# A change to a kernel

A Trainium2 kernel in raw Bass. Each change is traced through the code before it is run; then its result is given, and at the end why.

## The inputs

From the reference program:

~~~python
D_MODEL = 1024
BATCH = 1
SEQ = 1024
DEPTH = 1
N_HEADS = 8
QK_NOPE_DIM = 64
QK_ROPE_DIM = 32
QK_DIM = QK_NOPE_DIM + QK_ROPE_DIM
V_DIM = 64
Q_LORA = 256
KV_LORA = 256
ROPE_THETA = 10000.0
Q_BLOCK = 128
F_GROUPS = 4
F_GROUP_DIM = 128
F_DIM = F_GROUPS * F_GROUP_DIM
N_BRANCH = 2
IN_DIM = Q_LORA + KV_LORA + QK_ROPE_DIM + F_DIM + N_BRANCH * D_MODEL
SPLITS = (Q_LORA, Q_LORA + KV_LORA, Q_LORA + KV_LORA + QK_ROPE_DIM, Q_LORA + KV_LORA + QK_ROPE_DIM + F_DIM)
PEER_HEADS = 8
PEER_NKEYS = 128
PEER_EXPERTS = PEER_NKEYS * PEER_NKEYS
PEER_QDIM = 256
PEER_HALF = PEER_QDIM // 2
PEER_TOPK = 16
PEER_CHUNK = 128
DN_ALPHA = (2.0 * DEPTH) ** 0.25
DN_BETA = (8.0 * DEPTH) ** -0.25
LN_EPS = 1e-5
RMS_EPS = 1e-6
kernel_name = "hybrid_mla_fnet_peer_deepnorm_encoder"
_drawn_inputs = setup_inputs
def setup_inputs(seed: int = 0) -> dict:
    key = jax.random.key(seed)
    ks = jax.random.split(key, 24)
    f32 = jnp.float32
    def nrm(k, shape, scale):
        return jax.random.normal(k, shape, f32) * scale
    L = DEPTH
    return {
        'x': nrm(ks[0], (BATCH, SEQ, D_MODEL), 1.0),
        'ln0_g': 1.0 + nrm(ks[1], (D_MODEL,), 0.02),
        'ln0_b': nrm(ks[2], (D_MODEL,), 0.02),
        'w_in': nrm(ks[3], (L, D_MODEL, IN_DIM), D_MODEL ** -0.5),
        'b_in': nrm(ks[4], (L, IN_DIM), 0.02),
        'q_norm_g': 1.0 + nrm(ks[5], (L, Q_LORA), 0.02),
        'kv_norm_g': 1.0 + nrm(ks[6], (L, KV_LORA), 0.02),
        'w_uq': nrm(ks[7], (L, Q_LORA, N_HEADS * QK_DIM), Q_LORA ** -0.5),
        'w_uk': nrm(ks[8], (L, KV_LORA, N_HEADS * QK_NOPE_DIM), KV_LORA ** -0.5),
        'w_uv': nrm(ks[9], (L, KV_LORA, N_HEADS * V_DIM), DN_BETA * KV_LORA ** -0.5),
        'w_o_attn': nrm(ks[10], (L, N_HEADS * V_DIM, D_MODEL), (N_HEADS * V_DIM) ** -0.5),
        'w_fourier': nrm(ks[11], (L, F_DIM, D_MODEL), DN_BETA * F_DIM ** -0.5),
        'w_out': nrm(ks[12], (L, D_MODEL, D_MODEL), DN_BETA * D_MODEL ** -0.5),
        'b_out': nrm(ks[13], (L, D_MODEL), 0.02),
        'ln1_g': 1.0 + nrm(ks[14], (L, D_MODEL), 0.02),
        'ln1_b': nrm(ks[15], (L, D_MODEL), 0.02),
        'peer_w_q': nrm(ks[16], (L, D_MODEL, PEER_HEADS * PEER_QDIM), D_MODEL ** -0.5),
        'peer_keys': nrm(ks[17], (L, PEER_HEADS, 2, PEER_NKEYS, PEER_HALF), PEER_HALF ** -0.5),
        'peer_w_u': nrm(ks[18], (L, PEER_EXPERTS, D_MODEL), D_MODEL ** -0.5),
        'peer_w_v': nrm(ks[19], (L, PEER_EXPERTS, D_MODEL), DN_BETA),
        'ln2_g': 1.0 + nrm(ks[20], (L, D_MODEL), 0.02),
        'ln2_b': nrm(ks[21], (L, D_MODEL), 0.02),
    }
def setup_inputs(seed=0):
    import zlib
    import numpy as np
    out = dict(_drawn_inputs(seed))
    spreads = {}
    factors = {'b_in': 3.416, 'q_norm_g': 8.0, 'kv_norm_g': 8.0, 'ln2_g': 2.958, 'ln2_b': 2.748}
    for name, (base, spread) in spreads.items():
        noise = np.random.default_rng([zlib.crc32(name.encode()), seed]).standard_normal(out[name].shape)
        drawn = base * np.exp(spread * noise) if base else spread * noise
        out[name] = __import__('jax').numpy.asarray(drawn.astype(out[name].dtype))
    for name, factor in factors.items():
        out[name] = (out[name] * factor).astype(out[name].dtype)
    return out
~~~

## The kernel

This version passes the check below. Parts that the changes do not touch are left out, as marked.

~~~python
import math
from contextlib import ExitStack
import concourse.bass as bass
import numpy as np
from concourse import mybir
D = 1024
S = 1024
H, NOPE, ROPE, VD = 8, 64, 32, 64
QK = NOPE + ROPE
LORA = 256
FG, FD = 4, 128
PH, NK, HALF, TOPK = 8, 128, 128, 16
P = 128
ALPHA = 2.0 ** 0.25
LN_EPS, RMS_EPS = 1e-5, 1e-6
KD = D // P
TT = S // P
TILES = 2
GROUP = TILES * P
GROUPS = S // GROUP
SLOTS = PH * TOPK
# ... lines 22 to 34 stand in the diff
A0, A_PERIOD = 0, 5
M0, M_PERIOD = 85, 6
O0 = 133
# ... lines 38 to 43 left out
HAND1 = SLOTS - AHEAD - LEAD
HAND0 = STEPS - AHEAD - LEAD
assert T0 + T_PERIOD + IDS + 3 < HAND0 and T_PERIOD <= PSLOTS // 2 and T0 + PH * T_PERIOD <= STEPS
# ... lines 47 to 53 stand in the diff
    with ctx:
        def sb(name, shape, dt=fp32):
            return ctx.enter_context(nc.sbuf_tensor(name, shape, dt))
        def sem(name):
            return ctx.enter_context(nc.semaphore(name))
        hres_d = nc.dram_tensor("hres_spill", [S, D], fp32).ap()
        hT_d = nc.dram_tensor("hT_spill", [P, KD, S], fp32).ap()
        cqT_d = nc.dram_tensor("cqT_spill", [P, 2, S], fp32).ap()
        yT_d = nc.dram_tensor("yT_spill", [P, FG, S], fp32).ap()
        KT = sb("KT", [P, H, S])
        V = sb("V", [P, TT, H * VD])
        rows = sb("rows", [P, NU + NV, D])
        u_rows, v_rows = rows[:, 0:NU, :], rows[:, NU:NU + NV, :]
        wring = sb("wring", [P, NW, D])
        S2 = sb("S2", [P, TILES, 2 * PH, NK])
        hh = sb("hh", [P, 2 * TILES, D])
        h1_front, h1_peer = hh[:, 0:TILES, :], hh[:, TILES:2 * TILES, :]
        hT_g = sb("hT_g", [P, KD, GROUP])
        av = sb("av", [P, NAV, D])
        ln = sb("ln", [P, 4, D])
        keysT = sb("keysT", [P, 2 * PH, NK])
        yo = sb("yo", [P, 2, D])
        yT_g = yo[:, 0, :].rearrange("p (g t) -> p g t", g=FG)
        oT = yo[:, 1, :].rearrange("p (c t) -> p c t", c=4)
        cqT_g = sb("cqT_g", [P, 2, GROUP])
        o_sb = sb("o_sb", [P, H * VD])
        ybuf = sb("ybuf", [P, D])
# ... lines 81 to 85 left out
        bg = sb("bg", [P, 2, KD])
# ... lines 87 to 94 left out
        iota16 = sb("iota16", [P, TOPK])
# ... lines 96 to 98 left out
        dots = sb("dots", [P, 2, BATCH])
        act_out = sb("act_out", [P, 2, BATCH])
        coef = sb("coef", [P, 2, BATCH])
# ... lines 102 to 109 stand in the diff
        rq = small[:, 21:25]
        gqk = small[:, 25:29].rearrange("p (a b) -> p a b", b=2)
        bz = small[:, 29:33]
        bkr = small[:, 33:34]
        s2_flat = S2[:, :, :, :].rearrange("p t c n -> p t (c n)")
        probs, probsT = s2_flat[:, 0, 0:S], s2_flat[:, 0, S:2 * S]
        mT = s2_flat[:, 0, :].rearrange("p (c t) -> p c t", c=KD)
# ... lines 117 to 127 stand in the diff
        w_uv_sb = ln[:, 1, :].rearrange("p (k n) -> p k n", k=2)
        ln0 = KT[:, 0:3, :]
        h_t = KT[:, 3:5, :]
# ... lines 131 to 134 left out
        cqT_all = V[:, 4:8, :].rearrange("p a b -> p (a b)").rearrange("p (c t) -> p c t", c=2)
        ckvT_all = keysT[:, :, :].rearrange("p a b -> p (a b)").rearrange("p (c t) -> p c t", c=2)
        rope_all = yo[:, 0, :]
# ... lines 138 to 144 stand in the diff
        fA, fB = ps("fA", 1024), ps("fB", 1024)
        mB = ps("mB", 1024)
# ... lines 147 to 166 stand in the diff
        q_in, hT_in, yT_in, hres_in = (sem(n) for n in ("q_in", "hT_in", "yT_in", "hres_in"))
        w_in_s = [sem(f"w_landed{i}") for i in range(NW)]
        w_free = sem("w_free")
        q_ps, q_nope, q_rope, scores_ps, row_max, probs_sb, probsT_ps, probsT_sb, pv_ps = (
            sem(n) for n in ("q_ps", "q_nope", "q_rope", "scores_ps", "row_max", "probs_sb", "probsT_ps",
                             "probsT_sb", "pv_ps"))
        o_done, oT_ps, oT_sb = (sem(n) for n in ("o_done", "oT_ps", "oT_sb"))
        gates_sb, m_done = sem("gates_sb"), sem("m_done")
        var1, std1, h1_done, h1T_ps, h1T_sb = (
            sem(n) for n in ("var1", "std1", "h1_done", "h1T_ps", "h1T_sb"))
        qc_sb, s_ps, s_sb = (sem(n) for n in ("qc_sb", "s_ps", "s_sb"))
        gmax_done, gexp_done = sem("gmax_done"), sem("gexp_done")
        handed, h1_handed = sem("handed"), sem("h1_handed")
        u_in = [sem(f"u_landed{i}") for i in range(NU)]
        v_in = [sem(f"v_landed{i}") for i in range(NV)]
        u_free, scaled, y_read = sem("u_free"), sem("scaled"), sem("y_read")
        act_done, coef_done = sem("act_done"), sem("coef_done")
        av_free, yT_sb, y_ps = (sem(n) for n in ("av_free", "yT_sb", "y_ps"))
        var2, std2, out_ready, stored = (sem(n) for n in ("var2", "std2", "out_ready", "stored"))
        block = ctx.enter_context(nc.Block())
        def tok(t):
            return slice(t * P, (t + 1) * P)
# ... lines 189 to 201 left out
        def _(sp):
            def load(dst, src, s):
                sp.dma_start(dst, src).then_inc(s, 16)
            load(ident[:, :], ident_in, consts_in)
            load(x_t[:, 0, :], x[tok(0), :], x_in[0])
            for j in range(3):
                load(ln0[:, j, :], lnp[j:j + 1, :].to_broadcast([P, D]), ln0_in)
            load(blat, b_lat[0:1, :].to_broadcast([P, 512]), ln0_in)
# ... lines 210 to 222 stand in the diff
            sp.wait_ge(h0_done, TT)
            load(keys_sb, peer_keys.rearrange("c n d -> n c d"), keys_in)
            def stream(g):
                for c in range(CHUNKS):
                    sp.wait_ge(w_free, g * CHUNKS + c + 1)
                    n = 512 if c < WM0 else D
                    load(wring[:, c % NW, 0:n], wstream[c, :, 0:n], w_in_s[c % NW])
            sp.wait_ge(z_ps, 2 * FG)
            for g in range(GROUPS):
                stream(g)
        @block.gpsimd
        def _(pool):
            pool.wait_ge(ln0_in, 64)
            for i in range(TT):
# ... lines 237 to 241 left out
                nc.gpsimd.tensor_tensor(hres_t[:, i % 2, :], hres_t[:, i % 2, :], ln0[:, 2, :], ALU.add).then_inc(hres_sum, 1)
# ... lines 243 to 245 left out
            def gather_u(g, i):
# ... lines 247 to 251 left out
                pool.indirect_dma_start(
                    u_rows[:, ring(g, i, NU), :], None, peer_u,
                    bass.IndirectOffsetOnAxis(ap=ids_peer[:, t, s:s + 1], axis=0)).then_inc(u_in[ring(g, i, NU)], 16)
            def gather_v(g, i):
# ... lines 256 to 258 left out
                pool.indirect_dma_start(
                    v_rows[:, ring(g, i, NV), :], None, peer_v,
                    bass.IndirectOffsetOnAxis(ap=ids_peer[:, t, s:s + 1], axis=0)).then_inc(v_in[ring(g, i, NV)], 16)
# ... lines 262 to 272 left out
        def _(pe):
            mm = nc.tensor.matmul
# ... lines 275 to 279 left out
            for i in range(TT + 1):
# ... lines 281 to 295 left out
                if i < TT:
# ... lines 297 to 301 left out
                    for k in range(KD):
                        last = mm(m0[:, :], hT_all[:, k, tok(i)], w_lat_sb[:, k, :], start=k == 0, stop=k == KD - 1)
                    last.then_inc(lat_ps, 1)
            pe.wait_ge(w_z_in, 32)
            for n in range(2 * FG):
                g, half = divmod(n, 2)
                if positive(n - 3):
                    pe.wait_ge(z_sb, n - 3)
                for k in range(KD):
                    last = mm(banks[n % 4], w_z_sb[:, k, g * FD:(g + 1) * FD], hT_all[:, k, half * 512:(half + 1) * 512],
# ... lines 312 to 316 left out
            for half in range(2):
                for k in range(KD):
# ... lines 319 to 333 stand in the diff
                pair, half = divmod(n, 2)
                if positive(n - 1):
                    pe.wait_ge(k_sb, n - 1)
                for k in range(2):
                    last = mm((m0, m1)[n % 2][:, :], w_uk_sb[:, k, tok(pair)], ckvT_all[:, k, half * 512:(half + 1) * 512],
# ... lines 339 to 341 left out
            for i in range(TT):
                if positive(i - 1):
                    pe.wait_ge(v_sb, i - 1)
                for k in range(2):
                    last = mm((m0, m1)[i % 2][:, :], ckvT_all[:, k, tok(i)], w_uv_sb[:, k, :], start=k == 0, stop=k == 1)
# ... lines 347 to 349 left out
            for b in range(4):
                if positive(b - 1):
                    pe.wait_ge(keys_sbuf, b - 1)
                for j in range(4):
# ... lines 354 to 366 stand in the diff
            def front(g, m):
                for u in range(TILES * H):
                    a = A0 + A_PERIOD * u
                    qt, h = divmod(u, H)
                    if m == a and qt == 0:
# ... lines 372 to 385 left out
                        for k in range(2):
                            last = mm(m0[:, 0:GROUP], wring[:, (c0 + k) % NW, o:o + P], cqT_g[:, k, :],
# ... lines 388 to 432 left out
                for dc in range(KD):
                    a = M0 + M_PERIOD * dc
                    gb, yb = banks[dc % 2], banks[2 + dc % 2]
                    for j in range(2):
                        if m == a + 2 * j:
                            if dc == 0 and j == 0:
                                pe.wait_ge(hT_in, 16 + 16 * (g + 1))
# ... lines 440 to 470 left out
                for t in range(TILES):
                    if m == L0 + 4 + 4 * t:
                        pe.wait_ge(h1_done, g * TILES + t + 1)
                        for k in range(KD):
                            last = tr((fA, fB)[t][:, tok(k)], h1_front[:, t, tok(k)])
                        last.then_inc(h1T_ps, 1)
                for qc in range(2 * PH):
                    a = K0 + K_PERIOD * qc
                    if m == a:
# ... lines 480 to 487 left out
                        for k in range(KD):
                            last = mm(m0[:, (qc % 2) * GROUP:(qc % 2 + 1) * GROUP], w[:, tok(k)], hT_g[:, k, :],
                                      start=k == 0, stop=k == KD - 1)
                        last.then_inc(w_free, 1)
                    if m == a + 3:
# ... lines 493 to 495 left out
                        for t in range(TILES):
                            last = mm(m1[:, (qc % 2) * GROUP + t * P:(qc % 2) * GROUP + (t + 1) * P],
# ... lines 498 to 512 stand in the diff
                if i % SLOTS == 0 and positive(g * TILES + i // SLOTS):
                    pe.wait_ge(yT_sb, g * TILES + i // SLOTS)
                pe.wait_ge(scaled, NV + g * STEPS + i + 1)
                for k in range(KD):
                    last = mm(acc[:, tok(k)], av[:, i % NAV, tok(k)], ident[:, :], is_transpose=True,
                              start=i % SLOTS == 0 and k % 4 == 0, stop=i % SLOTS == SLOTS - 1, skip_group_check=True)
                last.then_inc(av_free, 1)
            def turn_back(g, t):
                pe.wait_ge(yT_sb, g * TILES + t + 1)
                pe.wait_ge((oT_sb, h1T_sb)[t], min(g + 2, GROUPS) * TILES)
                if positive(g * TILES + t):
                    pe.wait_ge(y_read, g * TILES + t)
                for k in range(KD):
                    last = mm(turned_to[t][:, tok(k)], ybuf[:, tok(k)], ident[:, :], is_transpose=True,
                              start=k % 4 == 0, stop=True, skip_group_check=True)
                last.then_inc(y_ps, 1)
            for m in range(STEPS):
                if has_slot(-1, m + LEAD, False):
                    peer(-1, m + LEAD)
                front(0, m)
                dft(m)
            for g in range(GROUPS):
                for m in range(STEPS):
# ... lines 536 to 545 stand in the diff
            def stats(n, src, var_ready):
                for half in range(2):
                    v.bn_stats(st[:, n, 6 * half:6 * half + 6], src[:, half * 512:(half + 1) * 512])
# ... lines 549 to 551 left out
                v.tensor_scalar(sd[:, n, 0:1], mv[:, n, 1:2], LN_EPS, None, ALU.add).then_inc(var_ready, 1)
            def normalise(n, dst, src, std_ready, count, gamma, beta, done):
                v.scalar_tensor_tensor(out=dst, in0=src, scalar=mv[:, n, 0:1], in1=gamma, op0=ALU.subtract, op1=ALU.mult)
                dve.wait_ge(std_ready, count)
                v.reciprocal(sd[:, n, 0:1], sd[:, n, 1:2])
                dve.drain()
                last = v.scalar_tensor_tensor(out=dst, in0=dst, scalar=sd[:, n, 0:1], in1=beta, op0=ALU.mult, op1=ALU.add)
# ... lines 559 to 563 left out
            def latents(i):
# ... lines 565 to 568 left out
                v.tensor_tensor(c, m0[:, :], blat, ALU.add).then_inc(lat_ms, 1)
                dve.drain()
                for j in range(2):
                    v.tensor_tensor_reduce(out=ybuf[:, j * LORA:(j + 1) * LORA], in0=c[:, j * LORA:(j + 1) * LORA],
                                           in1=c[:, j * LORA:(j + 1) * LORA], scale=1.0, scalar=0.0,
                                           op0=ALU.mult, op1=ALU.add, accum_out=rq[:, j:j + 1])
                dve.drain()
                v.tensor_scalar(rq[:, 0:2], rq[:, 0:2], 1.0 / LORA, RMS_EPS, ALU.mult, ALU.add).then_inc(lat_rms, 1)
# ... lines 577 to 585 left out
            for i in range(TT):
# ... lines 587 to 590 left out
                dve.drain()
                if i + 1 < TT:
                    stats0(i + 1)
# ... lines 594 to 599 stand in the diff
                dve.wait_ge(hres_out[i], 16 * (TT // 2))
            dve.wait_ge(h0T_ps, TT)
            for half in range(2):
                cols = slice(half * 512, (half + 1) * 512)
                dve.wait_ge(kr_ps, half + 1)
                bank = (m0, m1)[half]
                v.scalar_tensor_tensor(out=rope_tmp[64:96, 0:512], in0=bank[64:96, :], scalar=bkr[64:96, 0:1],
                                       in1=rope_all[64:96, cols], op0=ALU.add, op1=ALU.mult)
                v.scalar_tensor_tensor(out=ybuf[64:96, 0:512], in0=bank[96:128, :], scalar=bkr[96:128, 0:1],
                                       in1=rope_all[96:128, cols], op0=ALU.add, op1=ALU.mult)
                dve.drain()
# ... lines 611 to 623 stand in the diff
                v.tensor_copy(V[:, i, :], (m0, m1)[i % 2][:, :]).then_inc(v_sb, 1)
            for b in range(4):
# ... lines 626 to 634 stand in the diff
                v.max_index(idx16[:, 0:8], val16[:, 0:8], vals)
                dve.drain()
                v.match_replace(vals, val16[:, 0:8], vals, NEG)
# ... lines 638 to 641 left out
            def front(g, m):
                for u in range(TILES * H):
                    a = A0 + A_PERIOD * u
                    qt, h = divmod(u, H)
                    if m == a + 1 and qt == 0:
# ... lines 647 to 649 left out
                        v.tensor_tensor(prod[64:96, 0, :], m0[64:96, 0:GROUP], rope_g[64:96, :], ALU.mult)
                        v.tensor_tensor(prod[64:96, 1, :], m0[96:128, 0:GROUP], rope_g[96:128, :], ALU.mult)
                        dve.drain()
                        v.tensor_tensor(qT_g[64:96, h, :], prod[64:96, 0, :], prod[64:96, 1, :],
                                        ALU.add).then_inc(q_rope, 1)
# ... lines 655 to 676 left out
                for dc in range(KD):
                    if m == M0 + M_PERIOD * dc + 5:
# ... lines 679 to 683 left out
                        v.tensor_tensor(mT[:, dc, :], prod[:, 0, :], prod[:, 1, :], ALU.add).then_inc(m_done, 1)
# ... lines 685 to 697 left out
            def retrieve(g, t, m, t0, period):
# ... lines 699 to 713 left out
                for q in range(PAIRS):
                    a = t0 + period * (2 * q + 1) + IDS
                    heads, part = slice(2 * q, 2 * q + 2), slice(q * PSLOTS, (q + 1) * PSLOTS)
                    gates = gate_front[:, t, part].rearrange("p (h k) -> p h k", h=2)
                    if m == a:
# ... lines 719 to 721 left out
                        v.tensor_tensor(gates, cv[:, t, heads, :], cv[:, t, heads, 0:1].to_broadcast([P, 2, TOPK]),
                                        ALU.subtract).then_inc(gmax_done, 1)
# ... lines 724 to 740 left out
                    if m == a + 3:
                        dve.drain()
                        v.scalar_tensor_tensor(out=ids_peer[:, t, part], in0=cab[:, 0, :], scalar=float(NK),
                                               in1=cab[:, 1, :], op0=ALU.mult, op1=ALU.add).then_inc(handed, 1)
# ... lines 745 to 754 left out
            def dot(g, m, i):
# ... lines 756 to 769 left out
                v.tensor_tensor_reduce(out=row, in0=row, in1=h1, scale=1.0, scalar=0.0, op0=ALU.mult,
                                       op1=ALU.add, accum_out=dots[:, b, i % BATCH:i % BATCH + 1]).then_inc(u_free, 1)
            def coefs(g, k):
# ... lines 773 to 777 left out
                t, s0 = divmod(k * BATCH, SLOTS)
                v.tensor_tensor(coef[:, k % 2, :], act_out[:, k % 2, :], gate_peer[:, t, s0:s0 + BATCH],
                                ALU.mult).then_inc(coef_done, 1)
            def finish(g, t):
                dve.wait_ge(y_ps, g * TILES + t + 1)
                v.scalar_tensor_tensor(out=ybuf[:, :], in0=h1_peer[:, t, :], scalar=ALPHA, in1=turned_to[t][:, :],
                                       op0=ALU.mult, op1=ALU.add).then_inc(y_read, 1)
                dve.drain()
                stats(2, ybuf, var2)
            def finish_norm(g, t):
                normalise(2, ybuf[:, :], ybuf[:, :], std2, g * TILES + t + 1, ln[:, 2, :], ln[:, 3, :], out_ready)
                dve.drain()
            def peer(g, m, last):
                if has_slot(g, m + LEAD + AHEAD, last):
                    dot(g, m, m + LEAD + AHEAD)
# ... lines 793 to 810 stand in the diff
                    dve.wait_ge(ln_in, 64)
                peer(-1, m, False)
                front(0, m)
                dft(m)
            def group(g, last):
                for m in range(STEPS):
# ... lines 817 to 823 left out
                    if not last:
                        front(g + 1, m)
            for g in range(GROUPS - 1):
                group(g, False)
            group(GROUPS - 1, True)
        @block.scalar
        def _(act):
# ... lines 831 to 834 left out
            def load_queries(g):
                act.dma_start(cqT_g[:, :, :], cqT_d[:, :, bass.ds(g * GROUP, GROUP)]).then_inc(q_in, 16)
                act.dma_start(rope_g[64:128, :], rope_tab[:, bass.ds(g * GROUP, GROUP)]).then_inc(q_in, 16)
# ... lines 838 to 846 left out
            for i in range(TT + 1):
# ... lines 848 to 852 left out
                if i < TT:
                    act.wait_ge(h0T_ps, i + 1)
                    s.activation(hT_all[:, :, tok(i)], fA[:, :].rearrange("p (k t) -> p k t", k=KD),
                                 ACT.Copy).then_inc(h0T_sb, 1)
# ... lines 857 to 860 left out
                if i < TT:
                    act.wait_ge(hres_sum, i + 1)
                    act.dma_start(hres_d[tok(i), :], hres_t[:, i % 2, :]).then_inc(hres_out[i % 2], 16)
            act.drain()
            act.dma_start(hT_d, hT_all[:, :, :]).then_inc(hT_in, 16)
            act.dma_start(cqT_d, cqT_all).then_inc(stored, 16)
            for n in range(2 * FG):
                g, half = divmod(n, 2)
                act.wait_ge(z_ps, n + 1)
                s.activation(zT[:, g, half * 512:(half + 1) * 512], banks[n % 4], ACT.Identity,
# ... lines 871 to 880 stand in the diff
                act.wait_ge(k_ps, n + 1)
                for odd in range(2):
                    last = s.activation(KT[0:NOPE, 2 * pair + odd, half * 512:(half + 1) * 512],
                                        (m0, m1)[n % 2][odd * NOPE:(odd + 1) * NOPE, :], ACT.Copy)
                last.then_inc(k_sb, 1)
            for i in range(2):
                act.wait_ge(hres_out[i], 16 * (TT // 2))
# ... lines 888 to 896 stand in the diff
                    load_queries(g)
                for u in range(TILES * H):
                    a = A0 + A_PERIOD * u
                    qt, h = divmod(u, H)
                    if m == a + 1 and qt == 0:
                        act.wait_ge(q_ps, g * H + h + 1)
                        s.activation(qT_g[0:NOPE, h, :], m0[0:NOPE, 0:GROUP], ACT.Copy).then_inc(q_nope, 1)
# ... lines 904 to 909 left out
                    if h == H - 1 and m == a + 12:
                        act.wait_ge(oT_ps, g * TILES + qt + 1)
                        s.activation(oT[:, :, tok(qt)], m0[:, :].rearrange("p (c t) -> p c t", c=4),
                                     ACT.Copy).then_inc(oT_sb, 1)
                if m == A0 + A_PERIOD * (TILES * H - 1) + 3:
                    act.wait_ge(scores_ps, (g + 1) * TILES * H)
                    act.dma_start(hT_g[:, :, :], hT_d[:, :, bass.ds(g * GROUP, GROUP)]).then_inc(hT_in, 16)
# ... lines 917 to 932 left out
                for t in range(TILES):
# ... lines 934 to 936 left out
                    if m == L0 + 4 * t + 6:
                        act.wait_ge(h1T_ps, g * TILES + t + 1)
                        s.activation(hT_g[:, :, tok(t)], (fA, fB)[t][:, :].rearrange("p (k t) -> p k t", k=KD),
                                     ACT.Copy).then_inc(h1T_sb, 1)
                for qc in range(2 * PH):
                    a = K0 + K_PERIOD * qc
                    if m == a + 1:
# ... lines 944 to 946 left out
                        s.activation(qcT[:, qc % 2, :], m0[:, (qc % 2) * GROUP:(qc % 2 + 1) * GROUP],
                                     ACT.Copy).then_inc(qc_sb, 1)
                    if m == a + 4:
                        act.wait_ge(s_ps, g * 2 * PH + qc + 1)
                        s.activation(S2[:, :, qc, :],
                                     m1[:, (qc % 2) * GROUP:(qc % 2 + 1) * GROUP].rearrange("p (t n) -> p t n", t=TILES),
                                     ACT.Copy).then_inc(s_sb, 1)
                gate_exp(g, 0, m, T0, T_PERIOD)
            def gate_exp(g, t, m, t0, period):
                for q in range(PAIRS):
                    part = slice(q * PSLOTS, (q + 1) * PSLOTS)
                    if m == t0 + period * (2 * q + 1) + IDS + 1:
                        act.wait_ge(gmax_done, (g * TILES + t) * PAIRS + q + 1)
                        s.activation(gate_front[:, t, part], gate_front[:, t, part], ACT.Exp).then_inc(gexp_done, 1)
# ... lines 961 to 965 left out
            def scale(g, i):
# ... lines 967 to 972 left out
                s.activation(av[:, i % NAV, :], v_rows[:, ring(g, i, NV), :], ACT.Copy,
                             scale=coef[:, b, i % BATCH:i % BATCH + 1]).then_inc(scaled, 1)
            def evict(g, t):
                act.wait_ge(stored, 16 * (g * TILES + t) + 16)
                act.wait_ge(av_free, NAV + g * STEPS + (t + 1) * SLOTS)
                s.activation(ybuf[:, :], acc[:, :], ACT.Copy).then_inc(yT_sb, 1)
            def finish(g, t):
                act.wait_ge(var2, g * TILES + t + 1)
                s.activation(sd[:, 2, 1:2], sd[:, 2, 0:1], ACT.Sqrt).then_inc(std2, 1)
            def store(g, t):
# ... lines 983 to 998 stand in the diff
                        act.wait_ge(y_spilled[i], 16 * (FG // 2))
            def gelus(g, m, last):
                if m % BATCH == 2 and has_slot(g, m + LEAD + BATCH, last):
                    gelu(g, (m + LEAD) // BATCH + 1)
            for m in range(STEPS):
# ... lines 1004 to 1006 left out
                front(0, m)
                dft(m)
            def group(g, last):
                for m in range(STEPS):
# ... lines 1011 to 1017 left out
                    if not last:
                        front(g + 1, m)
# ... lines 1020 to 1028 left out
def kernel(**inputs):
# ... lines 1030 to 1036 left out
    swap = np.r_[ROPE // 2:ROPE, 0:ROPE // 2]
# ... lines 1038 to 1040 left out
    uq = np.concatenate([uq, uq[..., NOPE + swap]], axis=-1)
    chunks = []
    for half in range(2):
        for k in range(2):
            c = uq[k, :, 4 * half:4 * half + 4].reshape(P, 512)
            chunks.append(np.concatenate([c, c], axis=1))
    wo, wf = blocks(f["w_o_attn"][0]), blocks(f["w_fourier"][0])
    gw = blocks(w_in[:, g0:])
    for dc in range(KD):
        cols = slice(dc * P, (dc + 1) * P)
        for j in range(2):
            chunks.append(gw[:, :, j * D + dc * P:j * D + (dc + 1) * P].reshape(P, D))
        chunks.append(np.concatenate([wo[:, :, cols], wf[:, :, cols]], axis=1).reshape(P, D))
# ... lines 1054 to 1056 left out
        chunks.append(wq[:, :, qc * P:(qc + 1) * P].reshape(P, D))
    pos = np.arange(S, dtype=np.float32)
    inv = (1.0 / (np.float32(10000.0) ** (np.arange(0, ROPE, 2, dtype=np.float32) / ROPE))).astype(np.float32)
# ... lines 1060 to 1068 stand in the diff
    arrays = {
        "x": f["x"][0],
        "lnp": np.stack([f["ln0_g"], f["ln0_b"], f["b_out"][0], f["ln1_g"][0], f["ln1_b"][0],
# ... lines 1072 to 1074 left out
        "w_kr": blocks(np.concatenate([w_kr, w_kr[:, swap]], axis=1)),
        "b_lat": b_in[None, :kr0],
        "b_zT": b_in[z0:g0].reshape(FG, FD).T,
        "b_krT": np.concatenate([b_kr, b_kr[swap]])[:, None],
        "gqkv": np.stack([f["q_norm_g"][0].reshape(2, P), f["kv_norm_g"][0].reshape(2, P)]).transpose(2, 0, 1),
        "w_uk": blocks(f["w_uk"][0]),
        "w_uv": blocks(f["w_uv"][0]),
        "b_gate": b_in[g0:].reshape(2, KD, P).transpose(2, 0, 1),
        "wstream": np.stack(chunks),
        "peer_keys": f["peer_keys"][0].reshape(2 * PH, NK, HALF),
# ... lines 1085 to 1095 stand in the diff
    for name, a in arrays.items():
        a = np.ascontiguousarray(a)
        feeds[f"in_{name}"] = a
        args.append(nc.dram_tensor(f"in_{name}", a.shape, mybir.dt.from_np(a.dtype), kind="ExternalInput").ap())
    args.append(nc.dram_tensor("out_h", (S, D), mybir.dt.float32, kind="ExternalOutput").ap())
    layer_program(nc, *args)
    r = run_bass_kernel_spmd(nc, [feeds], core_ids=[0])
    return r.results[0]["out_h"].reshape(1, S, D)
~~~

## The check

Each version is built for the chip and then run in the instruction-level simulator with its race detector on. The run must end, and the outputs must be finite and agree with the reference within bounds. A version can fail by a data race, a semaphore race, a deadlock, NaN or inf, wrong values, a read of memory that it has not written, or a refusal by the build. The simulator fills memory that was never written with NaN and refuses most reads of bytes that still belong to an earlier tile.

## Change 1, to the kernel above

~~~diff
--- before.py
+++ after.py
@@ -22,13 +22,14 @@
 STEPS = TILES * SLOTS
 BATCH = 8
 AHEAD = 16
+DFT_PERIOD = 8
 LEAD = 40
 PAIRS = PH // 2
 PSLOTS = SLOTS // PAIRS
 NU = NV = 6
 NAV = 2
 NW = 4
-NDFT = 4
+EVEN, HALFK = S // 4 + 1, S // 4
 WQ0, WM0, WO0, WP0 = 0, 4, 4 + 3 * KD, 4 + 4 * KD
 CHUNKS = WP0 + 2 * PH
 NEG = -3.0e38
@@ -47,7 +48,7 @@
 assert R0 + R_PERIOD + IDS + 3 < HAND1 and R_PERIOD <= PSLOTS // 2 and R0 + PH * R_PERIOD < K0
 assert LEAD % BATCH == 0
 def layer_program(nc, x, lnp, w_lat, w_z, w_kr, b_lat, b_zT, b_krT, gqkv, w_uk, w_uv, b_gate, wstream,
-                  peer_keys, peer_u, peer_v, ident_in, dft_seq, dft_ch, rope_tab, iota_in, altern_in, out):
+                  peer_keys, peer_u, peer_v, ident_in, dft_mat, dft_ch, rope_tab, iota_in, mid_sign, out):
     fp32, i32, u32 = mybir.dt.float32, mybir.dt.int32, mybir.dt.uint32
     ALU, ACT, AX = mybir.AluOpType, mybir.ActivationFunctionType, mybir.AxisListType.X
     ctx = ExitStack()
@@ -102,8 +103,6 @@
         st = sb("st", [P, 3, 12])
         small = sb("small", [P, 34])
         nmax = small[:, 0:2]
-        altern = small[:, 2:3]
-        ymid = small[:, 3:7]
         gsum = small[:, 7:9]
         mv = small[:, 9:15].rearrange("p (a b) -> p a b", b=2)
         sd = small[:, 15:21].rearrange("p (a b) -> p a b", b=2)
@@ -117,11 +116,14 @@
         qT_g = hT_g
         onehot = sb("onehot", [P, PSLOTS, TOPK])
         hT_all = rows[:, 0:KD, :]
-        zcs = hT_all.rearrange("p t (g c) -> p t g c", g=FG)
+        zcs = rows[:, KD:KD + 4, :].rearrange("p a (b n) -> p (a b) n", b=2)
         zT = hh
+        fold = S2[:, :, :, :].rearrange("p t c n -> p (t c n)").rearrange("p (g n) -> p g n", g=FG)
+        zx = hh.rearrange("p g (x n) -> p g x n", x=4)
         w_lat_sb = S2[:, :, :, :].rearrange("p t c n -> p (t c n)").rearrange("p (k n) -> p k n", k=KD)
         w_z_sb = wring[:, :, :].rearrange("p a b -> p (a b)").rearrange("p (k n) -> p k n", k=KD)
-        dft_ring = ln[:, :, :].rearrange("p r (m n) -> p r m n", m=2)
+        dft_sb = ln[:, 2:4, :]
+        mid_sgn, mid_row = yo[0:1, 0, 0:EVEN], yo[0:1, 0, 512:1024]
         w_kr_sb = av[:, 0, 0:512].rearrange("p (k n) -> p k n", k=KD)
         dftc = av[:, 1, 0:2 * FD]
         w_uk_sb = ln[:, 0, :].rearrange("p (k n) -> p k n", k=2)
@@ -138,7 +140,6 @@
         keys_sb = hT_g[:, :, :].rearrange("p a b -> p (a b)").rearrange("p (c d) -> p c d", c=2 * PH)
         y_part = h1_peer
         rope_tmp = prod[:, :, :].rearrange("p a b -> p (a b)")
-        zsum = rope_tmp.rearrange("p (g c) -> p g c", g=FG)
         def ps(name, n):
             return ctx.enter_context(nc.psum_tensor(name, [P, n], fp32))
         acc = ps("acc", D)
@@ -147,20 +148,20 @@
         m0, m1 = mB[:, 0:512], mB[:, 512:1024]
         turned_to = (mB, fA)
         banks = (fA[:, 0:512], fA[:, 512:1024], fB[:, 0:512], fB[:, 512:1024])
-        cos_part, sin_part = acc[:, 0:512], acc[:, 512:1024]
+        cos_even, cos_odd = acc[:, 0:EVEN], acc[:, 512:512 + HALFK]
+        sin_both = acc[:, :].rearrange("p (b n) -> p b n", b=2)[:, :, HALFK:512]
         consts_in, ln0_in = sem("consts_in"), sem("ln0_in")
         x_in = [sem(f"x_in{i}") for i in range(2)]
         w_lat_in, w_z_in, w_kv_in, rope_in, keys_in, ln_in = (
             sem(n) for n in ("w_lat_in", "w_z_in", "w_kv_in", "rope_in", "keys_in", "ln_in"))
-        dft_in = [sem(f"dft_in{i}") for i in range(NDFT)]
+        dft_in, folded = sem("dft_in"), sem("folded")
         var0, std0, h0_done, hres_made, hres_sum, h0T_ps, h0T_sb = (sem(n) for n in ("var0", "std0", "h0_done", "hres_made", "hres_sum", "h0T_ps", "h0T_sb"))
         hres_out = [sem(f"hres_out{i}") for i in range(2)]
         lat_ps, lat_ms, lat_rms, lat_done, latT_ps, latT_sb = (
             sem(n) for n in ("lat_ps", "lat_ms", "lat_rms", "lat_done", "latT_ps", "latT_sb"))
         z_ps, z_sb, kr_ps, kr_sb, kr_all = (sem(n) for n in ("z_ps", "z_sb", "kr_ps", "kr_sb", "kr_all"))
         k_ps, k_sb, v_ps, v_sb = (sem(n) for n in ("k_ps", "k_sb", "v_ps", "v_sb"))
-        zc_ps, dft_used, y_mid, y_done = (sem(n) for n in ("zc_ps", "dft_used", "y_mid", "y_done"))
-        z_sum = sem("z_sum")
+        zc_ps, dft_used, sin_sb, y_done = (sem(n) for n in ("zc_ps", "dft_used", "sin_sb", "y_done"))
         zc_sb = [sem(f"zc_sb{i}") for i in range(2)]
         y_spilled = [sem(f"y_spilled{i}") for i in range(2)]
         keys_ps, keys_sbuf = sem("keys_ps"), sem("keys_sbuf")
@@ -210,13 +211,14 @@
             load(w_lat_sb, w_lat, w_lat_in)
             load(x_t[:, 1, :], x[tok(1), :], x_in[1])
             for dst, src in ((gqk[:, :, :], gqkv), (bz[:, :], b_zT), (bkr[64:128, :], b_krT),
-                             (bg[:, :, :], b_gate), (iota16[:, :], iota_in), (dftc, dft_ch), (altern[:, :], altern_in)):
+                             (bg[:, :, :], b_gate), (iota16[:, :], iota_in), (dftc, dft_ch), (mid_sgn, mid_sign)):
                 load(dst, src, consts_in)
             load(w_z_sb, w_z, w_z_in)
             load(w_kr_sb, w_kr, w_z_in)
             load(w_uk_sb, w_uk, w_kv_in)
             load(w_uv_sb, w_uv, w_kv_in)
             load(rope_all[64:128, :], rope_tab, rope_in)
+            load(dft_sb, dft_mat.rearrange("(h p) n -> p h n", p=P), dft_in)
             for i in range(2, TT):
                 sp.wait_ge(h0_done, i - 1)
                 load(x_t[:, i % 2, :], x[tok(i), :], x_in[i % 2])
@@ -319,15 +321,24 @@
                     last = mm((m0, m1)[half][64:128, :], w_kr_sb[:, k, :], hT_all[:, k, half * 512:(half + 1) * 512],
                               start=k == 0, stop=k == KD - 1)
                 last.then_inc(kr_ps, 1)
-            for n in range(TT * FG):
-                tt, g = divmod(n, FG)
+            for n in range(2 * FG):
+                g, pair = divmod(n, 2)
+                pe.wait_ge(folded, g + 1)
                 if n == 0:
-                    pe.wait_ge(hT_in, 16)
-                if g == 0 or n == 0:
                     pe.wait_ge(z_sb, 2 * FG)
                 if positive(n - 3):
-                    pe.wait_ge(zc_sb[n % 2], n // 2 - 1)
-                mm(banks[n % 4][:, 0:2 * FD], zT[:, g, tok(tt)], dftc, start=True, stop=True).then_inc(zc_ps, 1)
+                    pe.wait_ge(zc_sb[n % 2], (n - 4) // 2 + 1)
+                for x in range(2):
+                    for half in range(2):
+                        o = (2 * x + half) * FD
+                        last = mm(banks[n % 4][:, o:o + FD], zx[:, g, 2 * pair + x, tok(half)],
+                                  dftc[:, pair * FD:(pair + 1) * FD], start=True, stop=True)
+                last.then_inc(zc_ps, 1)
+            pe.wait_ge(zc_sb[0], 3)
+            for g in range(FG):
+                last = mm(banks[0][0:1, g * FD:(g + 1) * FD], fold[:, g, HALFK:HALFK + 1], dftc[:, 0:FD],
+                          start=True, stop=True)
+            last.then_inc(zc_ps, 1)
             pe.wait_ge(w_kv_in, 32)
             pe.wait_ge(kr_sb, 2)
             for n in range(H):
@@ -354,13 +365,9 @@
                     last = tr((m0, m1)[b % 2][:, tok(j)], keys_sb[:, 4 * b + j, :])
                 last.then_inc(keys_ps, 1)
             pe.wait_ge(keys_sbuf, 4)
-            for e in range(2):
-                pe.wait_ge(zc_sb[e], TT * FG // 2)
-            pe.wait_ge(z_sum, 1)
-            for g in range(FG):
-                last = mm(m0[:, g:g + 1], zsum[:, g, :], altern[:, 0:1], start=True, stop=True)
-            last.then_inc(y_mid, 1)
-            pe.wait_ge(y_mid, 2)
+            pe.wait_ge(zc_sb[0], FG + 1)
+            pe.wait_ge(zc_sb[1], FG)
+            pe.wait_ge(dft_in, 16)
             def chunk(g, c):
                 pe.wait_ge(w_in_s[c % NW], g * (16 * CHUNKS // NW) + 16 * (c // NW + 1))
                 return wring[:, c % NW, :]
@@ -498,15 +505,18 @@
                                       qcT[:, qc % 2, tok(t)], keysT[:, qc, :], start=True, stop=True)
                         last.then_inc(s_ps, 1)
             def dft(m):
-                if m % 2 == 1 and m < 2 * TT * FG:
-                    n = m // 2
-                    g, tt = divmod(n, TT)
-                    if tt == 0 and g > 0:
+                g, step = divmod(m, DFT_PERIOD)
+                if g < FG and step == 1:
+                    if g > 0:
                         pe.wait_ge(y_done, g)
-                    pe.wait_ge(dft_in[n % NDFT], 16 * (n // NDFT + 1))
-                    for cs, part in enumerate((cos_part, sin_part)):
-                        last = mm(part, zcs[:, tt, g, cs * FD:(cs + 1) * FD], dft_ring[:, n % NDFT, cs, :],
-                                  start=tt == 0, stop=tt == TT - 1)
+                    for x, (first, count) in enumerate(((0, EVEN), (512, HALFK), (EVEN, HALFK - 1), (512 + HALFK, HALFK))):
+                        cols = slice(first, first + count)
+                        for half in range(2):
+                            o = (2 * (x % 2) + half) * FD
+                            last = mm(acc[:, cols], zcs[:, 2 * g + x // 2, o:o + FD], dft_sb[:, half, cols],
+                                      start=half == 0, stop=half == 1 and x > 0)
+                        if x == 0:
+                            mm(acc[:, cols], mid_row[:, g * FD:(g + 1) * FD], mid_sgn, start=False, stop=True)
                     last.then_inc(dft_used, 1)
             def peer(g, i):
                 g, i = slot_of(g, i)
@@ -536,10 +546,10 @@
                     for t in range(TILES):
                         if m + LEAD == (t + 1) * SLOTS + 1:
                             turn_back(g, t)
+                    if g + 1 < GROUPS:
+                        front(g + 1, m)
                     if has_slot(g, m + LEAD, g + 1 == GROUPS):
                         peer(g, m + LEAD)
-                    if g + 1 < GROUPS:
-                        front(g + 1, m)
         @block.vector
         def _(dve):
             v = nc.vector
@@ -594,6 +604,20 @@
                 if i >= 1:
                     latents(i - 1)
             latents(TT - 1)
+            for g in range(FG):
+                dve.wait_ge(z_sb, 2 * g + 2)
+                z, a, b = zT[:, g, :], fold[:, g, 0:S // 2 + 1], fold[:, g, S // 2:S]
+                v.tensor_copy(a[:, 0:S // 2 + 1:S // 2], z[:, 0:S // 2 + 1:S // 2])
+                v.tensor_tensor(a[:, 1:S // 2], z[:, 1:S // 2], z[:, S - 1:S // 2:-1], ALU.add)
+                v.tensor_tensor(b[:, 1:S // 2], z[:, 1:S // 2], z[:, S - 1:S // 2:-1], ALU.subtract)
+                dve.drain()
+                v.tensor_tensor(zx[:, g, 0, :], a[:, 0:HALFK], a[:, S // 2:HALFK:-1], ALU.add)
+                v.tensor_tensor(zx[:, g, 1, :], a[:, 0:HALFK], a[:, S // 2:HALFK:-1], ALU.subtract)
+                v.tensor_tensor(zx[:, g, 2, 0:1], b[:, HALFK:HALFK + 1], b[:, HALFK:HALFK + 1], ALU.subtract)
+                v.tensor_tensor(zx[:, g, 2, 1:HALFK], b[:, 1:HALFK], b[:, S // 2 - 1:HALFK:-1], ALU.subtract)
+                v.tensor_copy(zx[:, g, 3, 0:1], b[:, HALFK:HALFK + 1])
+                v.tensor_tensor(zx[:, g, 3, 1:HALFK], b[:, 1:HALFK], b[:, S // 2 - 1:HALFK:-1],
+                                ALU.add).then_inc(folded, 1)
             dve.wait_ge(rope_in, 16)
             dve.wait_ge(consts_in, 16 * 8)
             for i in range(2):
@@ -611,13 +635,11 @@
                 v.tensor_tensor(KT[64:96, 0, cols], rope_tmp[64:96, 0:512], ybuf[64:96, 0:512],
                                 ALU.add).then_inc(kr_sb, 1)
                 dve.drain()
-            for n in range(0, TT * FG, 2):
-                tt, g = divmod(n, FG)
+            for n in range(0, 2 * FG, 2):
                 dve.wait_ge(zc_ps, n + 1)
-                v.tensor_copy(zcs[:, tt, g, :], banks[n % 4][:, 0:2 * FD]).then_inc(zc_sb[0], 1)
-            dve.wait_ge(zc_sb[0], TT * FG // 2)
-            dve.wait_ge(zc_sb[1], TT * FG // 2)
-            v.reduce_sum(zsum, zcs[:, :, :, 0:FD].rearrange("p t g c -> p g c t"), AX).then_inc(z_sum, 1)
+                v.tensor_copy(zcs[:, n, :], banks[n % 4]).then_inc(zc_sb[0], 1)
+            dve.wait_ge(zc_ps, 2 * FG + 1)
+            v.tensor_copy(mid_row, banks[0][0:1, :]).then_inc(zc_sb[0], 1)
             dve.wait_ge(stored, 16)
             for i in range(TT):
                 dve.wait_ge(v_ps, i + 1)
@@ -626,9 +648,6 @@
                 dve.wait_ge(keys_ps, b + 1)
                 v.tensor_copy(keysT[:, 4 * b:4 * b + 4, :].rearrange("p a b -> p (a b)"),
                               (m0, m1)[b % 2][:, :]).then_inc(keys_sbuf, 1)
-            dve.wait_ge(y_mid, 1)
-            v.tensor_copy(ymid[:, :], m0[:, 0:FG]).then_inc(y_mid, 1)
-            dve.drain()
             def topk(vals, val16, idx16):
                 v.max(val16[:, 0:8], vals)
                 dve.drain()
@@ -793,18 +812,19 @@
                 if m % BATCH == 5 and has_slot(g, m + LEAD + BATCH, last):
                     coefs(g, (m + LEAD) // BATCH + 1)
             def dft(m):
-                if m % (2 * TT) == 2 * TT - 1 and m < 2 * TT * FG:
-                    g = m // (2 * TT)
-                    dve.wait_ge(dft_used, TT * (g + 1))
+                g, step = divmod(m, DFT_PERIOD)
+                if g < FG and step == 3:
+                    dve.wait_ge(sin_sb, g + 1)
                     if g >= 2:
                         dve.wait_ge(y_spilled[g % 2], 16)
                     y = y_part[:, g % 2, :]
-                    v.tensor_copy(y[:, S // 2:S // 2 + 1], ymid[:, g:g + 1])
-                    v.tensor_copy(ybuf[:, 0:512], sin_part)
-                    dve.drain()
-                    v.tensor_tensor(y[:, 0:512], cos_part, ybuf[:, 0:512], ALU.add)
-                    v.tensor_tensor(y[:, S - 1:S // 2:-1], cos_part[:, 1:512], ybuf[:, 1:512],
-                                    ALU.subtract).then_inc(y_done, 1)
+                    even, odd = cos_even[:, 1:HALFK], cos_odd
+                    sin_even, sin_odd = ybuf[:, 1:HALFK], ybuf[:, HALFK:2 * HALFK]
+                    v.tensor_copy(y[:, 0:S // 2 + 1:S // 2], cos_even[:, 0:EVEN:HALFK])
+                    v.tensor_tensor(y[:, 2:S // 2:2], even, sin_even, ALU.add)
+                    v.tensor_tensor(y[:, S - 2:S // 2:-2], even, sin_even, ALU.subtract)
+                    v.tensor_tensor(y[:, 1:S // 2:2], odd, sin_odd, ALU.add)
+                    v.tensor_tensor(y[:, S - 1:S // 2:-2], odd, sin_odd, ALU.subtract).then_inc(y_done, 1)
                     dve.drain()
             for m in range(STEPS):
                 if m == L0:
@@ -871,10 +891,9 @@
                              bias=bz[:, g:g + 1]).then_inc(z_sb, 1)
             act.wait_ge(stored, 16)
             load_queries(0)
-            for n in range(1, TT * FG, 2):
-                tt, g = divmod(n, FG)
+            for n in range(1, 2 * FG, 2):
                 act.wait_ge(zc_ps, n + 1)
-                s.activation(zcs[:, tt, g, :], banks[n % 4][:, 0:2 * FD], ACT.Copy).then_inc(zc_sb[1], 1)
+                s.activation(zcs[:, n, :], banks[n % 4], ACT.Copy).then_inc(zc_sb[1], 1)
             act.wait_ge(kr_sb, 2)
             for n in range(H):
                 pair, half = divmod(n, 2)
@@ -888,9 +907,6 @@
             act.wait_ge(hT_in, 16)
             act.wait_ge(kr_all, H - 1)
             act.wait_ge(v_ps, TT)
-            for n in range(NDFT):
-                act.dma_start(dft_ring[:, n, :, :],
-                              dft_seq[:, tok(n), :].rearrange("m p n -> p m n")).then_inc(dft_in[n], 16)
             def front(g, m):
                 if m == 0 and positive(g):
                     act.wait_ge(handed, (g * TILES - 1) * PAIRS)
@@ -983,16 +999,15 @@
                 act.wait_ge(out_ready, g * TILES + t + 1)
                 act.dma_start(out[bass.ds(g * GROUP + t * P, P), :], ybuf[:, :]).then_inc(stored, 16)
             def dft(m):
-                n = m // 2 - 1 + NDFT
-                if m % 2 == 0 and NDFT <= n < TT * FG:
-                    act.wait_ge(dft_used, n - NDFT + 1)
-                    act.dma_start(dft_ring[:, n % NDFT, :, :],
-                                  dft_seq[:, tok(n % TT), :].rearrange("m p n -> p m n")).then_inc(dft_in[n % NDFT], 16)
-                if m % (2 * TT) == 1 and 0 < m // (2 * TT) <= FG:
-                    g = m // (2 * TT) - 1
+                g, step = divmod(m, DFT_PERIOD)
+                if g < FG and step == 2:
+                    act.wait_ge(dft_used, g + 1)
+                    s.activation(ybuf[:, 0:2 * HALFK].rearrange("p (b n) -> p b n", b=2), sin_both,
+                                 ACT.Copy).then_inc(sin_sb, 1)
+                if g < FG and step == 4:
                     act.wait_ge(y_done, g + 1)
                     act.dma_start(yT_d[:, g, :], y_part[:, g % 2, :]).then_inc(y_spilled[g % 2], 16)
-                if m == 2 * TT * FG + 2:
+                if m == DFT_PERIOD * FG:
                     for j in range(4):
                         act.dma_start(ln[:, j, :], lnp[3 + j:4 + j, :].to_broadcast([P, D])).then_inc(ln_in, 16)
                     for i in range(2):
@@ -1060,9 +1075,14 @@
     ang = (pos[None, :] * inv[:, None]).astype(np.float32)
     cos, sin = np.cos(ang), np.sin(ang)
     rope = np.concatenate([cos, cos, -sin, sin]).astype(np.float32)
-    n = np.arange(S)
-    w = 2 * math.pi * ((n[:, None] * n[None, :]) % S) / S
-    dft_seq = np.stack([np.cos(w), np.sin(w)])[:, :, :S // 2].astype(np.float32)
+    n = np.arange(S // 4)
+    even, odd = np.arange(0, S // 2 + 1, 2), np.arange(1, S // 2, 2)
+    def turn(rows, cols):
+        return 2 * math.pi * ((rows[:, None] * cols[None, :]) % S) / S
+    sin_rows = np.r_[S // 4, 1:S // 4]
+    dft_mat = np.concatenate([np.cos(turn(n, even)), np.sin(turn(n, even[1:-1])), np.cos(turn(n, odd)),
+                              np.sin(turn(sin_rows, odd))], axis=1).astype(np.float32)
+    mid_sign = np.cos(turn(np.array([S // 4]), even)).astype(np.float32)
     c = np.arange(FD)
     w = 2 * math.pi * ((c[:, None] * c[None, :]) % FD) / FD
     dft_ch = (np.concatenate([np.cos(w), -np.sin(w)], axis=1) / math.sqrt(S * FD)).astype(np.float32)
@@ -1085,11 +1105,11 @@
         "peer_u": f["peer_w_u"][0],
         "peer_v": f["peer_w_v"][0],
         "ident_in": np.eye(P, dtype=np.float32),
-        "dft_seq": dft_seq,
+        "dft_mat": dft_mat,
         "dft_ch": dft_ch,
         "rope_tab": rope,
         "iota_in": np.tile(np.arange(TOPK, dtype=np.float32), (P, 1)),
-        "altern_in": (1.0 - 2.0 * (np.arange(P) % 2)).astype(np.float32)[:, None],
+        "mid_sign": mid_sign,
     }
     nc = bacc.Bacc("TRN2", target_bir_lowering=False, num_devices=1, dynamic_dma_scratch_size=4096)
     args, feeds = [], {}
~~~

### Trace

1. The diff in order.
- Constants: `DFT_PERIOD = 8`; `NDFT` goes; `EVEN = 257`, `HALFK = 256`.
- Signature: `dft_mat` and `mid_sign` replace `dft_seq` and `altern_in`.
- Views: `altern` and `ymid` go; `zcs` moves to `rows` 8..11; `fold` over S2; `zx` over `hh`; `dft_sb` on `ln` rows 2..3; `mid_sgn` and `mid_row` on partition 0 of `yo`; `zsum` goes.
- PSUM views of `acc`: `cos_even`, `cos_odd`, `sin_both`.
- Semaphores: one `dft_in`; `folded`, `sin_sb` added; `y_mid`, `z_sum` removed.
- SP: loads `mid_sgn` and `dft_sb`.
- PE: 8 channel products plus a middle one; new final waits; new `dft`; `front` before `peer` in the group loop.
- DVE: fold block, four `zcs` copies, `mid_row`, new `dft`.
- ACT: four `zcs` copies, `dft` copies the sines, spills, `ln` load at m = 32.
- Host: the matrices.

2. Shapes of the fold. `fold` is 2·16·128 / 4 = 1024 per group. `a` covers 0..512, `b` covers 512..1023. Do they collide at 512? `b[:, 0]` is never written or read, so `a[:, 512]` survives. `z[:, S-1:S//2:-1]` is 1023..513, 511 elements, matching `a[:, 1:512]`. `a[:, 512:256:-1]` is 512..257, 256 elements, matching `a[:, 0:256]`. `b[:, 511:256:-1]` is 255 elements, matching `1:256`. All `zx` elements 0..255 are written for x = 0..3, including element 0 of x = 2 (a zero by subtraction) and of x = 3 (`b[256]`).

3. Does `zx` overwrite `z` while it is still read? `zx[:, g]` is the memory of `zT[:, g]`. The z reads come before `dve.drain()`, the `zx` writes after it, and the latter read only `fold`. ACT's z writes are covered by `dve.wait_ge(z_sb, 2 * g + 2)`. The drain also serves the read-after-write that the Trainium skill (VectorE) warns of. S2 earlier held `w_lat_sb`; z_sb follows all latent products in PE order, so those reads have ended.

4. Channel products. For n = 0..7, `g, pair = divmod(n, 2)`. Four products fill 512 columns of `banks[n % 4]`, each starting and stopping alone. Does a later start damage an earlier quarter? By the Trainium skill (PSUM) it clears bits, not data, and nothing accumulates there. Reuse: n = 4 waits zc_sb[0] ≥ 1 (copy of n = 0); n = 5 waits zc_sb[1] ≥ 1; n = 6 and 7 wait 2. The middle product waits zc_sb[0] ≥ 3, which is the copy of n = 4 from bank 0. The earlier z results in these banks are covered by `z_sb` ≥ 8 at n = 0.

5. Counts. DVE copies n = 0, 2, 4, 6, then waits zc_ps ≥ 9 and copies `mid_row`: zc_sb[0] ends at 5 = FG + 1. ACT makes four: zc_sb[1] = FG. Eight plus one zc_ps increments agree. Cycle? DVE folds first, needing only ACT's z_sb; then the rope part, needing kr_ps, which PE issued before its `folded` waits; then the copies. No cycle.

6. `zcs` location: rows 8..11 of 12, indexed 0..7 by 512 columns. The removed `pe.wait_ge(hT_in, 16)` guarded `hT_all`, rows 0..7, which the copies no longer overwrite. ACT still waits hT_in before `front`. The gathers that fill these `v_rows` depend on `handed`, later than `dft`. The views of `x_t` and `hres_t` are among left-out lines, so an alias with rows 8..11 cannot be excluded; no printed line places one there.

7. `yo` partition 0. `rope_all` is loaded and read on partitions 64..127 only, so `mid_sgn` (0..256) and `mid_row` (512..1023) are apart from it. `mid_sgn` keeps the eight loads of `consts_in`; DVE waits 16·8 before its fifth zc_sb[0] increment, which PE waits for. The reload of `yo` as yT needs spilled y, after the last middle product. PE's `dftc` rests on the consts wait of PE itself, ahead of its products; that line is left out and z_sb ≥ 8 is unchanged.

8. `dft` on PE, g = 0 at m = 1. Columns are 0:257, 512:768, 257:512, 768:1024; the host concatenates 257 + 255 + 256 + 256 = 1024, in the order even cosine, even sine, odd cosine, odd sine, as those slices need. Does x = 2's start in bank 0 clear x = 0's pending sum? x = 0 has finished both halves and the K = 1 product before x = 1 begins, so its data stays. The K = 1 product takes [1, 128] against [1, 257]: legal shapes on partition 0.

9. Mathematics. Pairing n with 512 − n: even cosine adds, odd cosine subtracts, even sine subtracts, odd sine adds, as `zx` does. Token 256 contributes (−1)^(k/2) for even k through `mid_sign`, nothing to odd cosines, and enters odd sine as row `S // 4` of `sin_rows`, meeting `zx[3, 0]`. `dft_ch` holds −sin, so y[k] is sum and y[1024 − k] difference.

10. Evacuation. ACT copies `acc` columns 256..511 and 768..1023 to `ybuf`; sine elements land at 1..255 and 256..511, as DVE reads. Outputs: 0 and 512; 2..510 with 1022..514, 255 each; 1..511 with 1023..513, 256 each. Every y element is written, and each DVE operation has one PSUM input. Bank conflict? dft_used, sin_sb and y_done order PE, ACT, DVE and the next PE group. ACT's next `ybuf` write follows y_done as well; its first follows kr_sb ≥ 2, after the rope reads.

11. Spills. Groups 2 and 3 wait y_spilled[g % 2] ≥ 16 before rewriting `y_part`; the last spill is at m = 28 and the `ln` load at m = 32, after y_done ≥ 4, so `dft_sb` is dead. The final waits of 32 per semaphore match two spills each. `dft_sb` itself lies clear of `w_uk_sb` and `w_uv_sb` on rows 0 and 1, and PE waits dft_in ≥ 16.

12. PE reorder in groups: can `front(g + 1, m)` block the peer slot that ACT needs? Slot m + LEAD − 2 was issued two steps earlier, so with NAV = 2 ACT's scaling at step m can proceed. The visible front stages consume results of earlier steps, such as a + 1 then later. `turn_back` still precedes both. Some `front` waits are left out; none visible closes a cycle.

13. Removed m0 use: front's first product in m0 follows `keys_sbuf` ≥ 4, so the lost y_mid wait is not missed. `fold` against later probs in S2: PE's read precedes the scores that feed them.

14. Weighing: no certain fault is found. The riskiest new access is ACT's copies into rows 8..11, ordered by zc_ps; second the reuse of `acc`, closed by `pe.wait_ge(y_done, g)`. The forecast is a pass, with residual doubt for left-out aliases and front waits.

Verdict before the run: it passes the check (chance of passing: 77 in 100).

### Result

The version passed the check. It also gave the right result on a Trainium2 chip.

## Why change 1 passed

A near version failed with a data race:

~~~text
PsumBankConflict: PSUM bank conflict (core 0): PE WRITE(fA) and the earlier Activation READ(fA) both use PSUM bank 2, partitions 0-31, and nothing orders them: the earlier instruction is Activation instruction #71 and engine PE is only synchronized with Activation instructions through #70.
Prior Instruction I-29322 : ACT Activation wait:S[z_ps]>=5 out=[dt.float32@hh_set+2048:[[4096, 128], [1, 512]]] in=[dt.float32@fA_set:[[1024, 128], [1, 512]], dt.float32@small_set+31:[[34, 128], [1, 1]], 1, 0] func=ActivationFunctionType.Identity  update:S[z_sb]++1
[cut]
~~~

From that version to this one:

~~~diff
--- before.py
+++ after.py
@@ -325,4 +325,6 @@
                 g, pair = divmod(n, 2)
                 pe.wait_ge(folded, g + 1)
+                if n == 0:
+                    pe.wait_ge(z_sb, 2 * FG)
                 if positive(n - 3):
                     pe.wait_ge(zc_sb[n % 2], (n - 4) // 2 + 1)
~~~

The easiest place to break is the first reuse of `banks` by the channel products. Product n = 0 writes `banks[0]`, the first 512 columns of `fA`, which ACT still has to read for z result n = 4.

`pe.wait_ge(folded, g + 1)` does not cover that read: for g = 0 it rests on DVE's `dve.wait_ge(z_sb, 2 * g + 2)`, so on two z copies only. PE's own z loop, `pe.wait_ge(z_sb, n - 3)`, ends at n = 7 with 4. ACT copies 0 to 3 are therefore known done, copy 4 is not.

The message says this: the Activation instruction waits `S[z_ps]>=5`, which is copy n = 4, and PE is synchronized through #70 only, while that copy is #71. The differing lines, `if n == 0:` with `pe.wait_ge(z_sb, 2 * FG)`, demand all eight copies before any of the four banks is rewritten. The code and the message decide the case. The Trainium skill (PSUM) adds that a TensorE write and a ScalarE read of one bank and quadrant at once raise an error on the chip; no chip run of the near version is shown. The kernel before the change had the same wait in its channel loop.

The trace in hindsight. The forecast was right. Step 4 decided it, with "The earlier z results in these banks are covered by `z_sb` ≥ 8 at n = 0", the very wait the near version lacks. It named the line without counting that `folded` ≥ 1 gives only 2 and the z loop only 4.



Step 6 (aliases of `x_t` and `hres_t`), step 7 (the constants wait behind `dftc`) and step 12 (front waits) rested on left-out lines. The passing run shows no fault there in the simulator, and the right result on the chip fits that.

To carry over. When a new consumer stage makes PE wait per group on a derived semaphore such as `folded`, count how many copies out of the reused PSUM banks that wait really implies, and check that the last reader of each bank is among them.
